# A change to a kernel

A Trainium2 kernel in Tile. Each change is traced through the code before it is run; then its result is given, and at the end why.

## The reference

~~~python
import numpy as np
def setup_inputs():
    batch = 8
    seq_len = 2048
    n_heads = 8
    d_head = 64
    return {
        "x": np.random.randn(batch, seq_len, n_heads, d_head).astype(np.float32),
        "cos": np.random.randn(seq_len, d_head // 2).astype(np.float32),
        "sin": np.random.randn(seq_len, d_head // 2).astype(np.float32),
    }
def reference(x: np.ndarray, cos: np.ndarray, sin: np.ndarray) -> np.ndarray:
    x1 = x[..., : x.shape[-1] // 2]
    x2 = x[..., x.shape[-1] // 2 :]
    cos = cos[None, :, None, :]
    sin = sin[None, :, None, :]
    out1 = x1 * cos - x2 * sin
    out2 = x1 * sin + x2 * cos
    return np.concatenate([out1, out2], axis=-1)
import numpy as _np_drawn
_drawn = setup_inputs
def setup_inputs():
    _np_drawn.random.seed(90595198)
    return _drawn()
~~~

## The kernel

This version passes the check below.

~~~python
import dataclasses
from contextlib import ExitStack
import concourse.bass as bass
import concourse.tile as tile
from concourse import bass_utils, mybir
from concourse._compat import with_exitstack
@with_exitstack
def kernel_body(
    ctx: ExitStack,
    tc: tile.TileContext,
    x: bass.AP,
    cos: bass.AP,
    sin: bass.AP,
    out: bass.AP,
):
    nc = tc.nc
    keep = tc.keep_in_program_order
    f32 = mybir.dt.float32
    PSUM = bass.MemoryType.PSUM
    B, S, H, D = x.shape
    Dh = D // 2
    P = 128
    HD = H * D
    R = S // P
    ROW = R * HD
    UNIT = 4 * HD
    NBUF = 5
    C = 512
    last = B - 1
    xv = x.rearrange("b (q r) h d -> b q (r h d)", q=P)
    ov = out.rearrange("b (q r) h d -> b q (r h d)", q=P)
    cos_src = cos.rearrange("(q r) d -> q r d", q=P)
    sin_src = sin.rearrange("(q r) d -> q r d", q=P)
    const_pool = ctx.enter_context(tc.tile_pool(name="const", bufs=1))
    tab_pool = ctx.enter_context(tc.tile_pool(name="tab", bufs=1, space=PSUM))
    oa_pool = ctx.enter_context(tc.tile_pool(name="oa", bufs=1, space=PSUM))
    ob_pool = ctx.enter_context(tc.tile_pool(name="ob", bufs=1, space=PSUM))
    t1_pool = ctx.enter_context(tc.tile_pool(name="t1p", bufs=2))
    t2_pool = ctx.enter_context(tc.tile_pool(name="t2p", bufs=3))
    xpool = ctx.enter_context(tc.tile_pool(name="xpool", bufs=NBUF))
    cos_sb = const_pool.tile([P, R, Dh], f32, tag="cb")
    sin_sb = const_pool.tile([P, R, Dh], f32, tag="sb")
    eye = const_pool.tile([P, P], f32, tag="eye")
    neye = const_pool.tile([P, P], f32, tag="neye")
    cos_ps = tab_pool.tile([P, R, Dh], f32, tag="cp")
    sin_ps = tab_pool.tile([P, R, Dh], f32, tag="sp")
    xts = {}
    def spans(sizes):
        lo = 0
        for n in sizes:
            yield lo, n
            lo += n
    def load(b):
        xt = xpool.tile([P, ROW], f32, tag="xt", name=f"xt{b}")
        for lo, n in spans([UNIT, UNIT, 2 * UNIT] if b == 0 else [ROW]):
            keep(nc.sync.dma_start(out=xt[:, lo : lo + n], in_=xv[b, :, lo : lo + n]))
            if b == 0 and lo == 0:
                keep(nc.sync.dma_start(out=cos_sb, in_=cos_src))
        xts[b] = xt
    def store(b, lo, n):
        queue = nc.sync if b == last else nc.scalar
        lo, n = lo * HD, n * HD
        keep(queue.dma_start(out=ov[b, :, lo : lo + n], in_=xts[b][:, lo : lo + n]))
    keep(nc.scalar.dma_start(out=sin_sb, in_=sin_src))
    for b in range(NBUF):
        load(b)
    keep(nc.gpsimd.memset(eye, 0.0))
    keep(
        nc.gpsimd.affine_select(
            out=eye,
            in_=eye,
            compare_op=mybir.AluOpType.not_equal,
            fill=1.0,
            base=0,
            pattern=[[-1, P]],
            channel_multiplier=1,
        )
    )
    keep(nc.scalar.mul(neye, eye, -1.0))
    keep(nc.scalar.copy(sin_ps, sin_sb))
    keep(nc.vector.tensor_copy(cos_ps, cos_sb))
    def tiles(b):
        if b == 0:
            return [2, 2, 4, 4, 4], "DCDCD"
        if b == last:
            return [4, 4, 4, 2, 2], "CDCDC"
        return [4, 4, 4, 4], "CDDD"
    def drains(b):
        if b == 0:
            return [2, 2, 2, 2, 4, 4], "BABAAA"
        if b == last:
            return [4, 2, 2, 2, 2, 2, 2], "ABABABA"
        return [4, 2, 4, 2, 4], "ABABA"
    def shares(b):
        if b == 0:
            return [4] * 4
        if b == last:
            return [8, 4, 4]
        return [R]
    def products(b, r0, nr, kind):
        n = nr * HD
        xk = xts[b][:, r0 * HD : r0 * HD + n].rearrange("p (r k d) -> p r k d", r=nr, d=Dh)
        def rep(a):
            a = a[:, r0 : r0 + nr, :]
            return dataclasses.replace(a, ap=[a.ap[0][:], a.ap[1][:], [0, 2 * H], a.ap[-1][:]])
        t1 = t1_pool.tile([P, n], f32, tag="t1")
        t2 = t2_pool.tile([P, n], f32, tag="t2")
        t1k = t1.rearrange("p (r k d) -> p r k d", r=nr, d=Dh)
        t2k = t2.rearrange("p (r k d) -> p r k d", r=nr, d=Dh)
        if kind == "D":
            keep(nc.gpsimd.tensor_mul(out=t2k, in0=xk, in1=rep(sin_sb)))
        keep(nc.vector.tensor_mul(out=t1k, in0=xk, in1=rep(cos_ps)))
        if kind == "C":
            keep(nc.vector.tensor_mul(out=t2k, in0=xk, in1=rep(sin_ps)))
        return t1, t2
    PAIR = 2 * H
    def drain(b, r0, nr, which, parts):
        n = nr * HD
        if which == "A":
            o = oa_pool.tile([P, n], f32, tag="oa")
        else:
            o = ob_pool.tile([P, n], f32, tag="ob")
        for r in range(r0, r0 + nr, 2):
            lo, t1, t2 = next(p for p in parts if p[0] <= r < p[0] + p[1].shape[-1] // HD)
            gs = slice((r - lo) * H, (r - lo) * H + PAIR)
            t1u = t1.rearrange("p (g u d) -> p g u d", u=2, d=Dh)
            t2u = t2.rearrange("p (g u d) -> p g u d", u=2, d=Dh)
            for u in range(2):
                at = u * (n // 2) + (r - r0) // 2 * C
                oc = o[:, at : at + C]
                nc.tensor.matmul(oc, eye, t1u[:, gs, u, :], start=True, stop=False)
                nc.tensor.matmul(
                    oc, eye if u else neye, t2u[:, gs, 1 - u, :], start=False, stop=True
                )
        xu = xts[b][:, r0 * HD : r0 * HD + n].rearrange("p (g u d) -> p u g d", u=2, d=Dh)
        keep(nc.scalar.copy(xu, o.rearrange("p (u g d) -> p u g d", u=2, d=Dh)))
    for b in range(B):
        sizes, kinds = tiles(b)
        pending = [(lo, n, w) for (lo, n), w in zip(spans(drains(b)[0]), drains(b)[1])]
        outs = list(spans(shares(b)))
        parts = []
        for (r0, nr), kind in zip(spans(sizes), kinds):
            parts.append((r0, *products(b, r0, nr, kind)))
            while pending and pending[0][0] + pending[0][1] <= r0 + nr:
                lo, n, which = pending.pop(0)
                drain(b, lo, n, which, parts)
                while outs and sum(outs[0]) <= lo + n:
                    store(b, *outs.pop(0))
        if b + NBUF <= last:
            load(b + NBUF)
_INS = ['x', 'cos', 'sin']
_OUTS = [((8, 2048, 8, 64), 'float32')]
def kernel(**inputs):
    import numpy as _np
    import concourse.bacc as _bacc
    import concourse.tile as _tile
    from concourse import mybir as _mybir
    from concourse.bass_utils import run_bass_kernel_spmd as _run
    nc = _bacc.Bacc("TRN2", target_bir_lowering=False, num_devices=1)
    arrays, args = {}, []
    for name in _INS:
        a = _np.ascontiguousarray(inputs[name])
        if a.dtype.kind in "iu":
            a = a.astype(_np.int64)
        arrays[f"in_{name}_dram"] = a
        args.append(nc.dram_tensor(f"in_{name}_dram", a.shape, _mybir.dt.from_np(a.dtype), kind="ExternalInput").ap())
    for i, (shape, dtype) in enumerate(_OUTS):
        dt = _mybir.dt.from_np(_np.dtype(dtype))
        args.append(nc.dram_tensor(f"out_{i}_dram", shape, dt, kind="ExternalOutput").ap())
    with _tile.TileContext(nc) as tc:
        kernel_body(tc, *args)
    r = _run(nc, [arrays], core_ids=[0])
    got = tuple(r.results[0][f"out_{i}_dram"] for i in range(len(_OUTS)))
    return got[0]
~~~

## The check

Each version is built for the chip and then run in the instruction-level simulator with its race detector on. The run must end, and the outputs must be finite and agree with the reference within bounds. A version can fail by a data race, a semaphore race, a deadlock, NaN or inf, wrong values, a read of memory that it has not written, or a refusal by the build. The simulator fills memory that was never written with NaN and refuses most reads of bytes that still belong to an earlier tile. Tile gives a tile its slot at its first write; tiles of one tag take their slots in the order in which the code first writes them, while other ready work may be reordered; a deadlock over slots is found when the kernel is built. The race detector takes semaphore waits and drains, with what follows from them, as order. Queue order serves between TensorE's matmuls and transposes, except in the row-tile case below; on another engine it does not order a compute instruction's write after an earlier compute instruction's read, whatever the distance. It also counts as data races, when nothing orders them, two engines on one PSUM bank and 32-partition quadrant, reads included; two matmuls from different row tiles of one tiling mode into one bank and quadrant; and two Pool instructions in which different Q7 cores both read or both write the same 16 partitions, the cores being counted from each operand's start partition. A wait on an engine's compute instruction covers its earlier compute instructions. Most reads of SBUF or PSUM bytes last written under another tensor's name are refused, padding included.

## Change 1, to the kernel above

~~~diff
--- before.py
+++ after.py
@@ -31,41 +31,67 @@
     ov = out.rearrange("b (q r) h d -> b q (r h d)", q=P)
     cos_src = cos.rearrange("(q r) d -> q r d", q=P)
     sin_src = sin.rearrange("(q r) d -> q r d", q=P)
-    const_pool = ctx.enter_context(tc.tile_pool(name="const", bufs=1))
-    tab_pool = ctx.enter_context(tc.tile_pool(name="tab", bufs=1, space=PSUM))
-    oa_pool = ctx.enter_context(tc.tile_pool(name="oa", bufs=1, space=PSUM))
-    ob_pool = ctx.enter_context(tc.tile_pool(name="ob", bufs=1, space=PSUM))
-    t1_pool = ctx.enter_context(tc.tile_pool(name="t1p", bufs=2))
-    t2_pool = ctx.enter_context(tc.tile_pool(name="t2p", bufs=3))
-    xpool = ctx.enter_context(tc.tile_pool(name="xpool", bufs=NBUF))
-    cos_sb = const_pool.tile([P, R, Dh], f32, tag="cb")
-    sin_sb = const_pool.tile([P, R, Dh], f32, tag="sb")
-    eye = const_pool.tile([P, P], f32, tag="eye")
-    neye = const_pool.tile([P, P], f32, tag="neye")
-    cos_ps = tab_pool.tile([P, R, Dh], f32, tag="cp")
-    sin_ps = tab_pool.tile([P, R, Dh], f32, tag="sp")
-    xts = {}
-    def spans(sizes):
-        lo = 0
-        for n in sizes:
-            yield lo, n
-            lo += n
+    pool = ctx.enter_context(tc.tile_pool(name="sb", bufs=1))
+    psum = ctx.enter_context(tc.tile_pool(name="ps", bufs=1, space=PSUM))
+    def sb(name, shape):
+        return pool.tile([P] + shape, f32, tag=name, name=name)
+    cos_sb = sb("cos_sb", [R, Dh])
+    sin_sb = sb("sin_sb", [R, Dh])
+    sgn = sb("sgn", [R, 2, Dh])
+    eye = sb("eye", [P])
+    xts = [sb(f"xt{i}", [ROW]) for i in range(NBUF)]
+    t2s = {"b4": sb("t2b4", [4 * HD]), "b2": sb("t2b2", [2 * HD])}
+    t2s["a0"] = sb("t2a0", [5 * HD])
+    t2s["a1"] = sb("t2a1", [5 * HD])
+    t1 = psum.tile([P, 5 * HD], f32, tag="t1", name="t1")
+    cos_ps = psum.tile([P, R, Dh], f32, tag="cp", name="cos_ps")
+    o = psum.tile([P, 2 * C], f32, tag="o", name="o")
+    class Count:
+        def __init__(self, name):
+            self.sem = nc.alloc_semaphore(name)
+            self.n = 0
+        def by(self, ins, n=1):
+            ins.then_inc(self.sem, n)
+            self.n += n
+            return self.n
+    def wait(engine, count, n):
+        engine.wait_ge(count.sem, n)
+    crit = tc.tile_critical(no_gpsimd_drain=True)
+    crit.__enter__()
+    dve, prod, mm, act = (Count(n) for n in ("dve", "prod", "mm", "act"))
+    pair = {"a0": Count("pair0"), "a1": Count("pair1")}
+    landed = {}
+    stored = {}
+    free = {k: None for k in t2s}
+    t1_read = None
     def load(b):
-        xt = xpool.tile([P, ROW], f32, tag="xt", name=f"xt{b}")
-        for lo, n in spans([UNIT, UNIT, 2 * UNIT] if b == 0 else [ROW]):
-            keep(nc.sync.dma_start(out=xt[:, lo : lo + n], in_=xv[b, :, lo : lo + n]))
+        parts = [(0, 4), (4, 4), (8, 8)] if b == 0 else [(0, R)]
+        if b >= NBUF:
+            for s in stored[b - NBUF]:
+                wait(nc.sync, s, 16)
+        for lo, n in parts:
+            s = Count(f"ld{b}_{lo}")
+            cols = slice(lo * HD, (lo + n) * HD)
+            s.by(nc.sync.dma_start(out=xts[b % NBUF][:, cols], in_=xv[b, :, cols]), 16)
+            for r in range(lo, lo + n):
+                landed[(b, r)] = s
             if b == 0 and lo == 0:
-                keep(nc.sync.dma_start(out=cos_sb, in_=cos_src))
-        xts[b] = xt
-    def store(b, lo, n):
-        queue = nc.sync if b == last else nc.scalar
-        lo, n = lo * HD, n * HD
-        keep(queue.dma_start(out=ov[b, :, lo : lo + n], in_=xts[b][:, lo : lo + n]))
-    keep(nc.scalar.dma_start(out=sin_sb, in_=sin_src))
+                cos_in.by(nc.sync.dma_start(out=cos_sb, in_=cos_src), 16)
+    def store(b, lo, n, needs):
+        engine = nc.sync if b == last else nc.scalar
+        for count, v in needs:
+            wait(engine, count, v)
+        s = Count(f"st{b}_{lo}")
+        cols = slice(lo * HD, (lo + n) * HD)
+        s.by(engine.dma_start(out=ov[b, :, cols], in_=xts[b % NBUF][:, cols]), 16)
+        stored.setdefault(b, []).append(s)
+    cos_in, sin_in = Count("cos_in"), Count("sin_in")
+    sin_in.by(nc.scalar.dma_start(out=sin_sb, in_=sin_src), 16)
     for b in range(NBUF):
         load(b)
-    keep(nc.gpsimd.memset(eye, 0.0))
-    keep(
+    eye0 = prod.by(nc.gpsimd.memset(eye, 0.0))
+    wait(nc.gpsimd, prod, eye0)
+    eye_done = prod.by(
         nc.gpsimd.affine_select(
             out=eye,
             in_=eye,
@@ -76,78 +102,128 @@
             channel_multiplier=1,
         )
     )
-    keep(nc.scalar.mul(neye, eye, -1.0))
-    keep(nc.scalar.copy(sin_ps, sin_sb))
-    keep(nc.vector.tensor_copy(cos_ps, cos_sb))
-    def tiles(b):
+    wait(nc.scalar, sin_in, 16)
+    nsin_done = act.by(nc.scalar.mul(sgn[:, :, 0, :], sin_sb, -1.0))
+    psin_done = act.by(nc.scalar.copy(sgn[:, :, 1, :], sin_sb))
+    wait(nc.vector, cos_in, 16)
+    cos_done = dve.by(nc.vector.tensor_copy(cos_ps, cos_sb))
+    def repeat(table, n):
+        dims = [table.ap[0][:], table.ap[1][:], [0, n]] + [d[:] for d in table.ap[2:]]
+        return dataclasses.replace(table, ap=dims)
+    def region(b, lo, n):
+        return xts[b % NBUF][:, lo * HD : (lo + n) * HD]
+    waited = set()
+    def sines(b, lo, n, buf):
+        xt = region(b, lo, n)
+        t2 = t2s[buf][:, : n * HD]
+        if free[buf]:
+            wait(nc.gpsimd, *free[buf])
+        if landed[(b, lo)] not in waited:
+            waited.add(landed[(b, lo)])
+            wait(nc.gpsimd, landed[(b, lo)], 16)
+        count = pair.get(buf, prod)
+        if b == 0 and lo == 0:
+            xu = xt.rearrange("p (g u d) -> p g u d", u=2, d=Dh)
+            tu = t2.rearrange("p (g u d) -> p g u d", u=2, d=Dh)
+            for u, tab in ((1, sin_sb), (0, sgn[:, :, 0, :])):
+                wait(nc.gpsimd, *((act, nsin_done) if u == 0 else (sin_in, 16)))
+                done = count.by(
+                    nc.gpsimd.tensor_mul(
+                        out=tu[:, :, u, :].rearrange("p (r h) d -> p r h d", h=H),
+                        in0=xu[:, :, 1 - u, :].rearrange("p (r h) d -> p r h d", h=H),
+                        in1=repeat(tab[:, lo : lo + n, :], H),
+                    )
+                )
+            wait(nc.gpsimd, act, psin_done)
+            return done
+        x5 = xt.rearrange("p (r h u d) -> p r h u d", r=n, h=H, u=2)
+        swapped = dataclasses.replace(
+            x5, offset=x5.offset + Dh, ap=[d[:] for d in x5.ap[:3]] + [[-Dh, 2], x5.ap[4][:]]
+        )
+        return count.by(
+            nc.gpsimd.tensor_mul(
+                out=t2.rearrange("p (r h u d) -> p r h u d", r=n, h=H, u=2),
+                in0=swapped,
+                in1=repeat(sgn[:, lo : lo + n], H),
+            )
+        )
+    def cosines(out, b, lo, n):
+        return nc.vector.tensor_mul(
+            out=out.rearrange("p (r k d) -> p r k d", r=n, d=Dh),
+            in0=region(b, lo, n).rearrange("p (r k d) -> p r k d", r=n, d=Dh),
+            in1=repeat(cos_ps[:, lo : lo + n, :], 2 * H),
+        )
+    def on_vector(b, lo, n, buf):
+        nonlocal t1_read
+        sines(b, lo, n, buf)
+        if t1_read:
+            wait(nc.vector, dve, t1_read)
+        else:
+            wait(nc.vector, landed[(b, lo)], 16)
+            wait(nc.vector, dve, cos_done)
+        both = pair[buf].by(cosines(t1[:, : n * HD], b, lo, n))
+        wait(nc.vector, pair[buf], both)
+        t1_read = dve.by(
+            nc.vector.tensor_add(
+                out=region(b, lo, n), in0=t1[:, : n * HD], in1=t2s[buf][:, : n * HD]
+            )
+        )
+        free[buf] = (dve, t1_read)
+        return dve, t1_read
+    copied = None
+    def on_tensor(b, lo, n, buf):
+        nonlocal copied
+        made = sines(b, lo, n, buf)
+        wait(nc.vector, prod, made)
+        ready = dve.by(cosines(region(b, lo, n), b, lo, n))
+        xt = region(b, lo, n)
+        t2 = t2s[buf]
+        wait(nc.tensor, dve, ready)
+        for j in range(0, n, 2):
+            if copied:
+                wait(nc.tensor, act, copied)
+            for k in range(2):
+                cs = slice((j + k) * HD, (j + k + 1) * HD)
+                oc = o[:, k * C : (k + 1) * C]
+                nc.tensor.matmul(oc, eye, xt[:, cs], start=True, stop=False)
+                ins = nc.tensor.matmul(oc, eye, t2[:, cs], start=False, stop=True)
+            summed = mm.by(ins)
+            wait(nc.scalar, mm, summed)
+            copied = act.by(nc.scalar.copy(xt[:, j * HD : (j + 2) * HD], o))
+        free[buf] = (mm, summed)
+        return act, copied
+    wait(nc.tensor, prod, eye_done)
+    for b in range(B):
         if b == 0:
-            return [2, 2, 4, 4, 4], "DCDCD"
-        if b == last:
-            return [4, 4, 4, 2, 2], "CDCDC"
-        return [4, 4, 4, 4], "CDDD"
-    def drains(b):
-        if b == 0:
-            return [2, 2, 2, 2, 4, 4], "BABAAA"
-        if b == last:
-            return [4, 2, 2, 2, 2, 2, 2], "ABABABA"
-        return [4, 2, 4, 2, 4], "ABABA"
-    def shares(b):
-        if b == 0:
-            return [4] * 4
-        if b == last:
-            return [8, 4, 4]
-        return [R]
-    def products(b, r0, nr, kind):
-        n = nr * HD
-        xk = xts[b][:, r0 * HD : r0 * HD + n].rearrange("p (r k d) -> p r k d", r=nr, d=Dh)
-        def rep(a):
-            a = a[:, r0 : r0 + nr, :]
-            return dataclasses.replace(a, ap=[a.ap[0][:], a.ap[1][:], [0, 2 * H], a.ap[-1][:]])
-        t1 = t1_pool.tile([P, n], f32, tag="t1")
-        t2 = t2_pool.tile([P, n], f32, tag="t2")
-        t1k = t1.rearrange("p (r k d) -> p r k d", r=nr, d=Dh)
-        t2k = t2.rearrange("p (r k d) -> p r k d", r=nr, d=Dh)
-        if kind == "D":
-            keep(nc.gpsimd.tensor_mul(out=t2k, in0=xk, in1=rep(sin_sb)))
-        keep(nc.vector.tensor_mul(out=t1k, in0=xk, in1=rep(cos_ps)))
-        if kind == "C":
-            keep(nc.vector.tensor_mul(out=t2k, in0=xk, in1=rep(sin_ps)))
-        return t1, t2
-    PAIR = 2 * H
-    def drain(b, r0, nr, which, parts):
-        n = nr * HD
-        if which == "A":
-            o = oa_pool.tile([P, n], f32, tag="oa")
+            plan = [("V", 0, 4, "a0"), ("T", 4, 4, "b4"), ("V", 8, 4, "a1"), ("V", 12, 4, "a0")]
+            shares = [(0, 4), (4, 4), (8, 4), (12, 4)]
+        elif b == last:
+            plan = [("T", 0, 4, "b4"), ("V", 4, 4, "a0"), ("V", 8, 4, "a1"), ("V", 12, 4, "a0")]
+            shares = [(0, 8), (8, 4), (12, 4)]
         else:
-            o = ob_pool.tile([P, n], f32, tag="ob")
-        for r in range(r0, r0 + nr, 2):
-            lo, t1, t2 = next(p for p in parts if p[0] <= r < p[0] + p[1].shape[-1] // HD)
-            gs = slice((r - lo) * H, (r - lo) * H + PAIR)
-            t1u = t1.rearrange("p (g u d) -> p g u d", u=2, d=Dh)
-            t2u = t2.rearrange("p (g u d) -> p g u d", u=2, d=Dh)
-            for u in range(2):
-                at = u * (n // 2) + (r - r0) // 2 * C
-                oc = o[:, at : at + C]
-                nc.tensor.matmul(oc, eye, t1u[:, gs, u, :], start=True, stop=False)
-                nc.tensor.matmul(
-                    oc, eye if u else neye, t2u[:, gs, 1 - u, :], start=False, stop=True
-                )
-        xu = xts[b][:, r0 * HD : r0 * HD + n].rearrange("p (g u d) -> p u g d", u=2, d=Dh)
-        keep(nc.scalar.copy(xu, o.rearrange("p (u g d) -> p u g d", u=2, d=Dh)))
-    for b in range(B):
-        sizes, kinds = tiles(b)
-        pending = [(lo, n, w) for (lo, n), w in zip(spans(drains(b)[0]), drains(b)[1])]
-        outs = list(spans(shares(b)))
-        parts = []
-        for (r0, nr), kind in zip(spans(sizes), kinds):
-            parts.append((r0, *products(b, r0, nr, kind)))
-            while pending and pending[0][0] + pending[0][1] <= r0 + nr:
-                lo, n, which = pending.pop(0)
-                drain(b, lo, n, which, parts)
-                while outs and sum(outs[0]) <= lo + n:
-                    store(b, *outs.pop(0))
+            plan = [("T", 0, 4, "b4"), ("V", 4, 5, "a0"), ("T", 9, 2, "b2"), ("V", 11, 5, "a1")]
+            shares = [(0, R)]
+        done = []
+        for kind, lo, n, buf in plan:
+            done.append((lo, n) + (on_vector if kind == "V" else on_tensor)(b, lo, n, buf))
+            while shares and sum(shares[0]) <= lo + n:
+                s0, sn = shares.pop(0)
+                needs = {}
+                for d0, dn, count, v in done:
+                    if s0 <= d0 < s0 + sn:
+                        needs[count] = max(v, needs.get(count, 0))
+                if b == last and not shares:
+                    final = (s0, sn)
+                    crit_needs = needs
+                else:
+                    store(b, s0, sn, needs.items())
         if b + NBUF <= last:
             load(b + NBUF)
+    store(last, *final, crit_needs.items())
+    for b in range(last + 1 - NBUF, B):
+        for s in stored[b]:
+            wait(nc.sync, s, 16)
+    crit.__exit__(None, None, None)
 _INS = ['x', 'cos', 'sin']
 _OUTS = [((8, 2048, 8, 64), 'float32')]
 def kernel(**inputs):
~~~

### Trace

1. Hunks in order.
- Pools: the tagged rotating pools go. One SBUF pool and one PSUM pool, `bufs=1`, hold named tiles: five `xt{i}`, `t2b4`, `t2b2`, `t2a0`, `t2a1`, tables, `sgn`, `eye`; PSUM holds `t1`, `cos_ps`, `o`.
- A `Count` class and `tc.tile_critical` replace Tile's ordering with hand semaphores `dve`, `prod`, `mm`, `act`, `pair0`, `pair1`, and one per load and store.
- `load`/`store` gain waits; batch b uses `xts[b % 5]`.
- Setup builds `sgn` = (-sin, sin) on ScalarE; `neye` and `sin_ps` go.
- `sines` (Pool), `on_vector` and `on_tensor` replace `products` and `drain`, with a `plan` per batch.
- The tail waits on the last stores.

2. Space. PSUM: `t1` is 5*512*4 = 10240 bytes, 5 banks; `cos_ps` is 16*32*4 = 2048 bytes, 1 bank; `o` is 4096 bytes, 2 banks. That makes 8 of 8. SBUF per partition: 5*32768 = 163840; the t2 tiles 8192+4096+10240+10240 = 32768; tables 2048+2048+4096+512 = 8704. The total is 205312 bytes, against roughly 212992 usable. It fits.

3. Are the new operands legal? Pool reads only SBUF: x, `sgn`, `sin_sb`, t2. The VectorE `tensor_add` has `t1` in PSUM and t2 in SBUF, and `cosines` has x in SBUF and `cos_ps` in PSUM, so each has one PSUM input, which the Trainium skill's PSUM page permits. The swapped view has r step 512 and h step 64, which fold to [64, 8n], then [-32, 2] and [1, 32]. The table view is [64, n], [0, 8] and a 64-long run. Three free dims suffice once adjacent dims fold. The matmul outputs are 512 fp32, one bank each.

4. Values. With u=0, t2 = x2 * (-sin); with u=1, t2 = x1 * sin. The first piece does the same with `sgn[:, :, 0, :]` for u=0 and `sin_sb` for u=1. Adding x*cos gives the reference formula on both paths: the V path adds on VectorE, the T path sums through two `eye` matmuls with start then stop. No sign fault appears.

5. Can a `pair` wait be met by the wrong increments? Piece (0,0) on `a0` has two Pool increments and one from VectorE, so `both` = 3. Later pieces add two. The next Pool increment on that buffer is behind `wait(nc.gpsimd, *free[buf])`, which names the `tensor_add` that follows the pair wait. Hence `both` needs every increment so far and no later one can substitute. `prod` is raised only by Pool, `mm` by TensorE, `act` by ScalarE, `dve` by VectorE. These waits are well defined.

6. WAR on T pieces. `cosines(region...)` overwrites x in place after `wait(nc.vector, prod, made)`, so Pool has read it. TensorE waits on `dve, ready`; ScalarE's copy into x waits on `mm, summed`, which follows the reads of that x. `o` is rewritten only after `wait(nc.tensor, act, copied)`, covering both banks. `b4`/`b2` are reused after `free = (mm, summed)`.

7. WAR on V pieces. `t1` is overwritten after `wait(nc.vector, dve, t1_read)`, and the add overwriting x follows `both`, which covers Pool's read and VectorE's own. This holds too.

8. RAW from the loads: who waits for x before VectorE reads it? Batch 0 has three loads: `ld0_0` (rows 0-3), `ld0_4` (rows 4-7), `ld0_8` (rows 8-15). Pool waits on each through `wait(nc.gpsimd, landed[(b, lo)], 16)`. VectorE's `on_vector` waits on `landed` only in the branch without `t1_read`, that is, once, for `ld0_0`.
- Piece V(0,4,a0): `t1_read` is None, so VectorE waits on `ld0_0` and `cos_done`. Ordered.
- Piece T(4,4,b4): VectorE waits on `prod, made`. Pool's product there came after its wait on `ld0_4`, so the order follows.
- Piece V(8,4,a1): `sines` puts Pool's wait on `ld0_8` and its product on the Pool queue. VectorE takes the other branch, `wait(nc.vector, dve, t1_read)`, which names its own earlier add. Then `pair[buf].by(cosines(t1[:, : n * HD], b, lo, n))` reads `xts[0]` columns 4096 to 6143. The wait on `pair[buf]` comes after this read.

9. Could any earlier VectorE wait imply `ld0_8`? Up to that read VectorE has waited on `cos_in`, `ld0_0`, `cos_done`, `pair0` = 3, `prod` for piece 4, and `t1_read`. Pool reached those increments before its wait on `ld0_8`. `cos_in` belongs to a DMA issued before `ld0_8` on the same queue, and the DMA page says neither queue nor engine order stands in for the completion semaphore; an earlier DMA's count says nothing of a later one in any case. So the write by `ld0_8` and VectorE's read of rows 8-11 are unordered.

10. Do other batches share the hole? V(12) of batch 0 follows the pair1 wait, whose Pool product waited on `ld0_8`. Batch 1 begins with T(0,4), whose `prod` wait covers `ld1_0`, one load for all 16 rows. Batches 2 to 7 likewise start with a T piece. The hole is that single read.

11. Reload and tail. `load(5)` on sync waits on all four stores of batch 0; each store waits on the `act`/`dve` values of its pieces, for instance share (12,4) on the last add. The last batch's final store goes to sync after its needs, and the tail waits on the stores of batches 3 to 7. ScalarE waits on `dve` before stores, and VectorE waits on nothing later from ScalarE, so no cycle shows.

12. Timing of the hole. `ld0_8` moves 2 MiB behind about 2.3 MiB, while VectorE must first sit through two 2048-element Pool products of roughly 4.5 µs each. The data may well have landed in the simulated run, so a NaN or unwritten read is possible but less likely. The lack of order exists on every schedule.

13. Weighing: space, operands, values and semaphore counts all close; the one fault is VectorE's `cosines` read of batch 0 rows 8-11 against the `ld0_8` write. The forecast is a data race report, with an unwritten read as the lesser alternative.

Verdict before the run: it fails with a data race (chance of passing: 6 in 100).

### Result

The version failed with a data race.

~~~text
RaceCondition: Single-core race (core 0)
READ(xt0_65) without proper synchronization with prior op WRITE(xt0_65) that updates ld0_8 to 16, but this READ only waited on ld0_8 >= 0. The prior op is SDMA packets on HWDGE queue of SP (qSPDynamicHW) engines 0,1,2,3,4,5,6,7,8,9,10,11,12,13,14,15 (#3 on engine 0).
Prior Instruction I-83 :  SP DMACopy out=[dt.float32@xt0_65_set+4096:[[8192, 128], [1, 4096]]] in=[dt.float32@in_x_dram_set+4096:[[8192, 128], [1, 4096]]] queue=qSPDynamicHW mode=Copy oob_is_err=True cce_op=AluOpType.bypass single_packet=False ant_dge_precooked=True  update:S[ld0_8]+=16
Current Instruction I-135 : DVE TensorTensor wait:S[dve]>=2 out=[dt.float32@t1_74_set:[[2560, 128], [1, 2048]]] in=[dt.float32@xt0_65_set+4096:[[8192, 128], [1, 2048]], dt.float32@cos_ps_75_set+256:[[512, 128], [32, 4], [0, 16], [1, 32]]] op=AluOpType.mult  update:S[pair1]++1
~~~

## Trying a fix

Steps 8 and 9 found this. The prior op I-83 is the `ld0_8` load at offset 4096; I-135 is `cosines` for piece V(8,4,a1), with only `dve` >= 2 in front and `pair1` raised after its read. VectorE needs the load's full 16 before that read in either branch of `on_vector`.

~~~diff
--- before.py
+++ after.py
@@ -160,6 +160,6 @@
             wait(nc.vector, dve, t1_read)
         else:
-            wait(nc.vector, landed[(b, lo)], 16)
             wait(nc.vector, dve, cos_done)
+        wait(nc.vector, landed[(b, lo)], 16)
         both = pair[buf].by(cosines(t1[:, : n * HD], b, lo, n))
         wait(nc.vector, pair[buf], both)
~~~

Every V piece now has VectorE wait for its own load's 16 before `cosines` reads x, so `ld0_8` is ordered before I-135. T pieces stay covered by `prod`. Each load is issued before its piece and depends only on earlier stores, so no cycle arises; no count or space total changes. A fault hidden behind this first report remains possible, but the waits on `pair`, `mm`, `act` and the stores close when recounted, so a pass is likely. Chance of passing: 88 in 100.

The patched version passed the check.

The run confirms that ordering this read after its load is enough for the check; the patched version was not run on a chip. The patch cures the fault. Only V(8,4,a1) needed the added wait: V(0,4,a0) already had it, and at the other V pieces the order already held through Pool's wait on the load and a later VectorE wait on Pool's product. `dve` >= 2 is the wait that the message prints for I-135; the waits that VectorE passed earlier are those of step 9.

## Why change 1 failed

The deciding rule is in the Trainium skill's DMA page: only the full completion count says that the data has landed. A wait by Pool on that count serves VectorE only through a later wait that VectorE passes before its own read. On a chip the read could take bytes that have not arrived and give wrong products, depending on timing (not run). In the kernel before the change, Tile generated the order from its own dependency tracking.

The trace in hindsight. The forecast was right, by the real cause. Step 8 decided it: it followed VectorE's waits to V(8,4,a1) and found the `pair` wait after the read; step 9 shut out every indirect order. Both hold.

Three steps hold a false detail. Step 3 lists t2 among what Pool reads; Pool's `tensor_mul` only writes it, and it lies in SBUF either way. Step 9 says that Pool reached all the increments it lists; only those of `prod` and two of the three of `pair0` are Pool's, while the others come from loads and from VectorE. None of them follows the completion of `ld0_8`, so its conclusion stands. Step 12 says "two 2048-element Pool products"; the first piece runs as two products of 4*8*32 = 1024 elements, so three products come before, of 1024, 1024 and 2048. The 4096-element total is unchanged, and nothing rested on it.

The patched version keeps the layout, operands and semaphore scheme outside this wait, which supports steps 2 to 7 and 11 under the check. Whether the data had landed by the time of the failing read stays open.

To carry over. When hand-written semaphores replace Tile's ordering, list for each engine's first read of each separately loaded piece the wait that engine has already passed; a wait by another engine counts only if a later wait links to it before the read.
